# Start-up reordered: row 0's max and exp go ahead of the label transposes, and the column-number table is written in two parts

A Trainium2 kernel in Tile, reviewed for correctness before it was run.

## The reference

~~~python
import numpy as np
def setup_inputs():
    batch, seq_len, vocab = 8, 1024, 8192
    logits = np.random.randn(batch, seq_len, vocab).astype(np.float32)
    labels = np.random.randint(0, vocab, (batch, seq_len)).astype(np.int32)
    return {
        "logits": logits,
        "labels": labels,
    }
def reference(logits: np.ndarray, labels: np.ndarray) -> np.ndarray:
    logits_max = np.max(logits, axis=-1, keepdims=True)
    exp_logits = np.exp(logits - logits_max)
    softmax = exp_logits / np.sum(exp_logits, axis=-1, keepdims=True)
    batch, seq_len, vocab = logits.shape
    one_hot = np.zeros_like(logits)
    batch_idx = np.arange(batch)[:, None]
    seq_idx = np.arange(seq_len)[None, :]
    one_hot[batch_idx, seq_idx, labels] = 1.0
    return (softmax - one_hot).astype(np.float32)
import numpy as _np_drawn
_drawn = setup_inputs
def setup_inputs():
    _np_drawn.random.seed(115843249)
    return _drawn()
~~~

## The kernel before

This version passed the check below.

~~~python
from contextlib import ExitStack
import concourse.bass as bass
import concourse.tile as tile
from concourse import mybir
from concourse._compat import with_exitstack
P = 128
G = 2
SLOTS = 3
R = SLOTS * G
@with_exitstack
def tile_cross_entropy_backward_kernel(
    ctx: ExitStack,
    tc: tile.TileContext,
    logits: bass.AP,
    labels: bass.AP,
    out: bass.AP,
):
    nc = tc.nc
    fp32 = mybir.dt.float32
    i32 = mybir.dt.int32
    i16 = mybir.dt.int16
    Act = mybir.ActivationFunctionType
    Alu = mybir.AluOpType
    x_nv = logits.flatten_outer_dims()
    o_nv = out.flatten_outer_dims()
    N, V = x_nv.shape
    T = N // P
    B = T // G
    lab_bp = labels.rearrange("a b -> (a b)").rearrange("(b q) -> b q", q=G * P)
    x_b = x_nv.rearrange("(b j p) v -> b p j v", p=P, j=G)
    o_b = o_nv.rearrange("(b j p) v -> b p j v", p=P, j=G)
    const = ctx.enter_context(tc.tile_pool(name="const", bufs=1))
    psum = ctx.enter_context(tc.tile_pool(name="psum", bufs=1, space=bass.MemoryType.PSUM))
    X = const.tile([P, SLOTS, G, V], fp32)
    lab_raw = const.tile([B, G * P], labels.dtype)
    lab_f = const.tile([B, G, P], fp32)
    ident = const.tile([B, B], fp32)
    lab = const.tile([P, G, B], fp32)
    m, s, r = (const.tile([P, T], fp32, name=n) for n in ("m", "s", "r"))
    iota = psum.tile([P, V], i16)
    lab_ps = iota[:].bitcast(fp32)[:, :T].rearrange("p (j b) -> p j b", j=G)
    sem = tc.alloc_semaphore
    first_got = sem("got00")
    lab_got = sem("lab_got")
    labels_in = nc.scalar.dma_start(out=lab_raw[:], in_=lab_bp)
    labels_in.then_inc(lab_got, 16)
    for _ in range(3):
        nc.sync.wait_ge(lab_got, 0)
    first = nc.sync.dma_start(out=X[:, 0, 0, :], in_=x_b[0, :, 0, :])
    first.then_inc(first_got, 16)
    tc.keep_in_program_order(first)
    begun = nc.scalar.nop()
    tc.keep_in_program_order(begun)
    for early in (labels_in, first):
        tc.no_tile_sem_insts.add(early.ins.name)
        tc.add_to_no_dep_group("early", early.ins)
    tc.declare_no_dep(begun.ins, group="early", reason="ordered by their own semaphores")
    tc.declare_fence(begun.ins, group="early")
    with tc.tile_critical(sync_engine=mybir.EngineType.DVE) as section:
        got = [[sem(f"got{i}{q}") if i + q else first_got for q in range(2)] for i in range(SLOTS)]
        put = [[sem(f"put{i}{q}") for q in range(2)] for i in range(SLOTS)]
        dve, pe, pool = (sem(n) for n in ("dve", "pe", "pool"))
        count = {}
        def run(engine, waits, counter, method, **operands):
            for w in waits[:-1]:
                engine.wait_ge(*w)
            instruction = getattr(engine, method)(**operands)
            for w in waits[-1:]:
                instruction._wait_ge(*w)
            step = 16 if method == "dma_start" else 1
            instruction.then_inc(counter, step)
            count[counter.name] = count.get(counter.name, 0) + step
            return counter, count[counter.name]
        w_raw = (lab_got, 16)
        w = run(nc.gpsimd, [], pool, "memset", ap=ident[:], constant=0.0)
        w_ident = run(
            nc.gpsimd, [w], pool, "affine_select",
            out=ident[:], in_=ident[:], compare_op=Alu.not_equal, fill=1.0,
            base=0, pattern=[[-1, B]], channel_multiplier=1,
        )
        made = X[:, SLOTS - 1, G - 1, :].bitcast(i16)[:, :V]
        w_made = run(
            nc.gpsimd, [], pool, "iota", out=made, pattern=[[1, V]], base=0, channel_multiplier=0
        )
        step = mybir.dt.size(labels.dtype) // 4
        lab32 = lab_raw[:].bitcast(i32).rearrange("b (j p s) -> b j p s", j=G, s=step)
        w_lab = run(nc.vector, [w_raw], dve, "tensor_copy", out=lab_f[:], in_=lab32[:, :, :, 0])
        for j in range(G):
            w = run(
                nc.tensor, [w_ident, w_lab], pe, "transpose",
                out=lab_ps[:, j, :], in_=lab_f[:, j, :], identity=ident[:],
            )
        w_turned = run(nc.vector, [w], dve, "tensor_copy", out=lab[:], in_=lab_ps)
        w_iota = run(
            nc.vector, [w_turned, w_made], dve, "tensor_scalar",
            out=iota[:].bitcast(i32), in0=made.bitcast(i32), scalar1=0, scalar2=None, op0=Alu.bitwise_or,
        )
        def per_parity(name):
            return [sem(f"{name}{j}") for j in range(G)]
        max_of, exp_of, inv_of, scl_of, sub_of = map(per_parity, ("max", "exp", "inv", "scl", "sub"))
        def slot(k):
            return X[:, k // G, k % G, :]
        def column(a, k):
            return a[:, k : k + 1]
        def load(t):
            b, j = divmod(t, G)
            k = t % R
            after = [(put[k // G][q], t // R * 16) for q in range(G)] if t >= R else []
            after = after[j : j + 1] or [w_iota] * (t == R - 1)
            run(nc.sync, after, got[k // G][j], "dma_start", out=slot(k), in_=x_b[b, :, j, :])
        def row_max(k, n):
            run(
                nc.vector, [(got[k // G][k % G], n)], max_of[k % G], "tensor_reduce",
                out=column(m, k), in_=slot(k), axis=mybir.AxisListType.X, op=Alu.max, negate=True,
            )
        def row_exp(k, n):
            run(
                nc.scalar, [(max_of[k % G], n)], exp_of[k % G], "activation", out=slot(k),
                in_=slot(k), func=Act.Exp, bias=column(m, k), scale=1.0, accum_out=column(s, k),
            )
        def invert(k, n):
            run(
                nc.vector, [(exp_of[k % G], n)], inv_of[k % G], "reciprocal",
                out=column(r, k), in_=column(s, k),
            )
        def row_scale(k, n, c=slice(0, V)):
            run(
                nc.scalar, [(inv_of[k % G], n)], scl_of[k % G], "activation", out=slot(k)[:, c],
                in_=slot(k)[:, c], func=Act.Copy, bias=0.0, scale=column(r, k),
            )
        def subtract(k, n, label, c=slice(0, V)):
            run(
                nc.vector, [(scl_of[k % G], n)], sub_of[k % G], "scalar_tensor_tensor",
                out=slot(k)[:, c], in0=iota[:, c], scalar=label, in1=slot(k)[:, c],
                op0=Alu.is_equal, op1=Alu.subtract, reverse1=True,
            )
        def store(k, n, target, c=slice(0, V)):
            run(
                nc.scalar, [(sub_of[k % G], n)], put[k // G][k % G], "dma_start",
                out=target[:, c], in_=slot(k)[:, c],
            )
        def counter(engine, first):
            reg = engine.alloc_register(f"from{first}")
            engine.reg_mov(reg, first)
            return reg
        ROUNDS = T // R
        count[first_got.name] = 16
        for t in range(1, T):
            load(t)
        row_max(0, 16)
        row_exp(0, 1)
        for t in range(R):
            k, n = t % R, t // G + 1
            invert(k, n)
            row_max((k + 1) % R, 16 * ((t + 1) // R + 1))
            subtract(k, n, lab[:, t % G, t // G : t // G + 1])
        done = [counter(nc.vector, SLOTS + q + 1) for q in range(SLOTS)]
        landed = counter(nc.vector, 32)
        with nc.vector.Fori(SLOTS, ROUNDS * SLOTS, SLOTS) as b:
            for k in range(R):
                invert(k, done[k // G])
                if k == R - 1:
                    nc.vector.reg_add(landed, landed, 16)
                row_max((k + 1) % R, landed)
                subtract(k, done[k // G], lab[:, k % G, bass.ds(b + k // G, 1)])
            for reg in done:
                nc.vector.reg_add(reg, reg, SLOTS)
        done = [counter(nc.scalar, q + 1) for q in range(SLOTS)]
        with nc.scalar.Fori(0, ROUNDS * SLOTS, SLOTS) as b:
            for k in range(R):
                row_scale(k, done[k // G])
                if k == R - 1:
                    for reg in done[: SLOTS - 1]:
                        nc.scalar.reg_add(reg, reg, SLOTS)
                row_exp((k + 1) % R, done[(k + 1) % R // G])
                target = o_b[bass.ds(b + k // G, 1), :, k % G, :]
                store(k, done[k // G], target.rearrange("o p v -> (o p) v"))
            nc.scalar.reg_add(done[-1], done[-1], SLOTS)
        for t in range(ROUNDS * R, T - 1):
            k, n = t % R, t // G + 1
            invert(k, n)
            row_max(k + 1, 16 * (ROUNDS + 1))
            row_scale(k, n)
            row_exp(k + 1, n + k % G)
            subtract(k, n, lab[:, t % G, t // G : t // G + 1])
            store(k, n, o_b[t // G, :, t % G, :])
        k, n = (T - 1) % R, B
        invert(k, n)
        for q in range(4):
            c = slice(q * V // 4, (q + 1) * V // 4)
            row_scale(k, n, c)
            subtract(k, n + q, lab[:, G - 1, B - 1 : B], c)
        half = V // 2
        store(k, n + 1, o_b[B - 1, :, G - 1, :], slice(0, half))
        stored = {}
        for t in range(T):
            stored[t % R] = stored.get(t % R, 0) + 16
        for q in sorted(range(R), key=lambda q: (k - q) % R):
            nc.tensor.wait_ge(put[q // G][q % G], stored[q])
        nc.scalar.wait_ge(sub_of[k % G], n + 3)
    last = nc.scalar.dma_start(out=o_b[B - 1, :, G - 1, half:], in_=slot(k)[:, half:])
    tc.declare_no_dep(last.ins, f"I-{int(last.ins.name[2:]) + 9}", reason="ordered by the section's own semaphores")
_INS = ['logits', 'labels']
_OUTS = [((8, 1024, 8192), 'float32')]
def kernel(**inputs):
    import numpy as _np
    import concourse.bacc as _bacc
    import concourse.tile as _tile
    from concourse import mybir as _mybir
    from concourse.bass_utils import run_bass_kernel_spmd as _run
    nc = _bacc.Bacc("TRN2", target_bir_lowering=False, num_devices=1)
    arrays, args = {}, []
    for name in _INS:
        a = _np.ascontiguousarray(inputs[name])
        if a.dtype.kind in "iu":
            a = a.astype(_np.int64)
        arrays[f"in_{name}_dram"] = a
        args.append(nc.dram_tensor(f"in_{name}_dram", a.shape, _mybir.dt.from_np(a.dtype), kind="ExternalInput").ap())
    for i, (shape, dtype) in enumerate(_OUTS):
        dt = _mybir.dt.from_np(_np.dtype(dtype))
        args.append(nc.dram_tensor(f"out_{i}_dram", shape, dt, kind="ExternalOutput").ap())
    with _tile.TileContext(nc) as tc:
        tile_cross_entropy_backward_kernel(tc, *args)
    r = _run(nc, [arrays], core_ids=[0])
    got = tuple(r.results[0][f"out_{i}_dram"] for i in range(len(_OUTS)))
    return got[0]
~~~

## The change

The start-up of the kernel is rearranged so that ScalarE can begin the first `Exp` while VectorE is still preparing the labels and the column numbers. VectorE now copies the labels, takes the maximum of tile 0, turns the labels, writes the first 7936 column numbers into PSUM, and inverts tile 0's sum. It writes the last `LATE = 256` numbers only after that, so that they overlap ScalarE's scaling of tile 0. The first `subtract` waits explicitly for that late part, and the load that overwrites the staging area still waits for `w_iota`.

~~~diff
--- before.py
+++ after.py
@@ -6,8 +6,9 @@
 P = 128
 G = 2
 SLOTS = 3
 R = SLOTS * G
+LATE = 256
 @with_exitstack
 def tile_cross_entropy_backward_kernel(
     ctx: ExitStack,
     tc: tile.TileContext,
@@ -81,28 +82,20 @@
         made = X[:, SLOTS - 1, G - 1, :].bitcast(i16)[:, :V]
         w_made = run(
             nc.gpsimd, [], pool, "iota", out=made, pattern=[[1, V]], base=0, channel_multiplier=0
         )
-        step = mybir.dt.size(labels.dtype) // 4
-        lab32 = lab_raw[:].bitcast(i32).rearrange("b (j p s) -> b j p s", j=G, s=step)
-        w_lab = run(nc.vector, [w_raw], dve, "tensor_copy", out=lab_f[:], in_=lab32[:, :, :, 0])
-        for j in range(G):
-            w = run(
-                nc.tensor, [w_ident, w_lab], pe, "transpose",
-                out=lab_ps[:, j, :], in_=lab_f[:, j, :], identity=ident[:],
-            )
-        w_turned = run(nc.vector, [w], dve, "tensor_copy", out=lab[:], in_=lab_ps)
-        w_iota = run(
-            nc.vector, [w_turned, w_made], dve, "tensor_scalar",
-            out=iota[:].bitcast(i32), in0=made.bitcast(i32), scalar1=0, scalar2=None, op0=Alu.bitwise_or,
-        )
         def per_parity(name):
             return [sem(f"{name}{j}") for j in range(G)]
         max_of, exp_of, inv_of, scl_of, sub_of = map(per_parity, ("max", "exp", "inv", "scl", "sub"))
         def slot(k):
             return X[:, k // G, k % G, :]
         def column(a, k):
             return a[:, k : k + 1]
+        def number_columns(waits, c):
+            return run(
+                nc.vector, waits, dve, "tensor_scalar", out=iota[:, c].bitcast(i32),
+                in0=made[:, c].bitcast(i32), scalar1=0, scalar2=None, op0=Alu.bitwise_or,
+            )
         def load(t):
             b, j = divmod(t, G)
             k = t % R
             after = [(put[k // G][q], t // R * 16) for q in range(G)] if t >= R else []
@@ -127,11 +120,11 @@
             run(
                 nc.scalar, [(inv_of[k % G], n)], scl_of[k % G], "activation", out=slot(k)[:, c],
                 in_=slot(k)[:, c], func=Act.Copy, bias=0.0, scale=column(r, k),
             )
-        def subtract(k, n, label, c=slice(0, V)):
-            run(
-                nc.vector, [(scl_of[k % G], n)], sub_of[k % G], "scalar_tensor_tensor",
+        def subtract(k, n, label, c=slice(0, V), also=()):
+            run(
+                nc.vector, [*also, (scl_of[k % G], n)], sub_of[k % G], "scalar_tensor_tensor",
                 out=slot(k)[:, c], in0=iota[:, c], scalar=label, in1=slot(k)[:, c],
                 op0=Alu.is_equal, op1=Alu.subtract, reverse1=True,
             )
         def store(k, n, target, c=slice(0, V)):
@@ -144,17 +137,32 @@
             engine.reg_mov(reg, first)
             return reg
         ROUNDS = T // R
         count[first_got.name] = 16
+        step = mybir.dt.size(labels.dtype) // 4
+        lab32 = lab_raw[:].bitcast(i32).rearrange("b (j p s) -> b j p s", j=G, s=step)
+        w_lab = run(
+            nc.vector, [w_raw, (first_got, 16)], dve, "tensor_copy", out=lab_f[:], in_=lab32[:, :, :, 0]
+        )
+        row_max(0, 16)
+        row_exp(0, 1)
+        for j in range(G):
+            w = run(
+                nc.tensor, [w_ident, w_lab], pe, "transpose",
+                out=lab_ps[:, j, :], in_=lab_f[:, j, :], identity=ident[:],
+            )
+        w_turned = run(nc.vector, [w], dve, "tensor_copy", out=lab[:], in_=lab_ps)
+        number_columns([w_turned, w_made], slice(0, V - LATE))
+        invert(0, 1)
+        w_iota = number_columns([], slice(V - LATE, V))
         for t in range(1, T):
             load(t)
-        row_max(0, 16)
-        row_exp(0, 1)
         for t in range(R):
             k, n = t % R, t // G + 1
-            invert(k, n)
+            if t:
+                invert(k, n)
             row_max((k + 1) % R, 16 * ((t + 1) // R + 1))
-            subtract(k, n, lab[:, t % G, t // G : t // G + 1])
+            subtract(k, n, lab[:, t % G, t // G : t // G + 1], also=[w_iota] * (t == 0))
         done = [counter(nc.vector, SLOTS + q + 1) for q in range(SLOTS)]
         landed = counter(nc.vector, 32)
         with nc.vector.Fori(SLOTS, ROUNDS * SLOTS, SLOTS) as b:
             for k in range(R):
~~~

## The check

The check is the build for the chip, then a run in the instruction-level simulator with its race detector on. The run must end, and the outputs must be finite and agree with the reference within bounds. The ways it can end:

A. it passes
B. a data race: two accesses to the same memory (SBUF, PSUM or DRAM) that nothing orders
C. a semaphore race: a wait that different increments can meet, or an increment or clear that is not ordered with a wait and can change what the wait sees
D. deadlock or hang: instructions wait on each other for ever, whether the build finds the cycle, the simulator stops, or the run times out
E. NaN or inf turns up in an output or on the way
F. wrong values: finite, but they differ from the reference by more than the check allows
G. a read of memory that was never written or still holds another tile's data, or an access out of bounds
H. the build refuses the kernel: no space, an operand or instruction that the hardware rules do not allow, or a check of the builder such as low-precision accumulation
I. the chip stops the program with an error

## The review, before the run

With T = 64, B = 32, R = 6 and ROUNDS = 10, only the start-up changes. The VectorE loop, the ScalarE loop, the tail and the final store keep their text and their counts.

**New VectorE order.** It is `w_lab` (dve 1), `row_max(0)`, `w_turned` (dve 2), numbers 0..7935 (dve 3), `invert(0)`, numbers 7936..8191 (dve 4), `row_max(1)`, `subtract(0)`, then as before. `if t:` drops the second `invert(0)`, so `inv_of[0]` still gets exactly one increment for tile 0.

**PSUM table `iota` (riskiest).** The late write now follows `invert(0)`. The old chain from `invert` through ScalarE's `row_scale` to `scl_of` therefore no longer covers the last 256 columns.
- The first reader is `subtract(0)`, and `also=[w_iota] * (t == 0)` adds a wait for dve 4. Reaching 4 needs all four VectorE increments, so both parts and `lab` are complete.
- Later subtracts follow on the same in-order queue, behind that wait.

**`made`, staged in `X[:, 2, 1, :]`.**
- GpSimd writes it, and the first `number_columns` waits for `w_made` (pool 3).
- The second call has `[]`, but it stands behind that wait on the same queue.
- The next writer is `load(5)`, which keeps `[w_iota] * (t == R - 1)`. That is now dve 4, after both reads. `w_iota` is assigned before the `load` loop runs.

**`lab_ps` in bank 0 overlaps `iota`.** Both PE transposes finish before `w_turned` (pe 2). The first `number_columns` waits for `w_turned` before overwriting those bytes. The late part writes bytes 15872..16383, which lie in bank 7, and PE is finished by then. No two engines meet in a bank.

**`lab_f` and `lab_raw`.** The copy waits for `lab_got` 16 and now also for `first_got` 16. Both DMAs are issued before the section, so the extra wait only delays the copy. PE waits for dve 1, and dve 2 cannot come before both transposes.

**Tile 0.**
- `row_max(0, 16)` waits for the first load.
- `row_exp` waits for `max_of[0]` 1.
- `invert(0, 1)` waits for `exp_of[0]` 1.
- ScalarE's first loop trip waits for `inv_of[0]` 1.
- ScalarE's own order is still `row_exp(0)` and then the loop.

**Deadlock.** `invert(0)` needs only `row_exp(0)`, which needs only `row_max(0)`, and that is earlier on VectorE. Loads 1 to 4 have no wait, so `row_max(1)` gets its data. Load 5 needs dve 4, which depends on nothing from loads 1 to 5. Load 6 needs tile 0's store, which depends on neither load 5 nor load 6. No cycle is found.

**Semaphore ambiguity.** `first_got` reaches 32 only through `load(6)`, which waits for `put[0][0]` 16. That follows `subtract(0)`, so both waits for 16 are long past. The `exp_of`, `inv_of` and `max_of` successors remain behind their consumers. `dve` has only VectorE as its producer.

**Shapes and operands.** 7936 and 256 int16 elements become 3968 and 128 int32 elements. Both start offsets are even, so the PSUM writes remain aligned 4-byte words, as the Trainium skill's PSUM page requires. The previous version already bitcast a sliced, offset AP (`made.bitcast(i32)`). The two slices cover all 8192 columns, so no PSUM bytes are left unwritten.

**Call signatures.** `also` comes after `c`, so the tail's positional `c` still binds correctly. Register waits in the loop still arrive as a one-element list.

**The name offset `+ 9`.** It counts forward from `last`, and no tile or later instruction was added, so it should still name the same instruction.

**Numerics.** The arithmetic and the values are unchanged.

The place that deserves the least trust is the wait-free late `number_columns([], ...)` together with its reader. It holds because of `also` on `subtract(0)` and the raised `w_iota` on `load(5)`.

A 92%, B 3%, C 1%, D 1%, E 0.5%, F 0.5%, G 0.5%, H 1%, I 0.5%.

Forecast: A.

## The result

The version passed the check.

## An earlier try

An earlier version of this change failed with a data race:

~~~text
RaceCondition: Single-core race (core 0)
WRITE(iota_69) without proper synchronization with prior op READ(iota_69) which is DVE instruction #3, but this WRITE is only synchronized with DVE instructions through #1.
Prior Instruction I-91 : DVE TensorCopy wait:S[pe]>=2 out=[dt.float32@lab_65_set:[[64, 128], [1, 64]]] in=[dt.float32@iota_69_set:[[4096, 128], [1, 64]]]  update:S[dve]++1
Current Instruction I-92 : DVE TensorScalarPtr wait:S[pool]>=3 out=[dt.int32@iota_69_set:[[4096, 128], [1, 3968]]] in=[dt.int32@X_61_set+40960:[[49152, 128], [1, 3968]], 0] op0=AluOpType.bitwise_or reverse0=False op1=AluOpType.bypass reverse1=False apply_transpose=False is_tensor_scalar_addr=False is_scalar_tensor_tensor=False is_tensor_tensor_scan=False negate_second_output=False  update:S[dve]++1
Prior Instruction Traceback:
Current Instruction Traceback:
~~~

From that version to this one:

~~~diff
--- before.py
+++ after.py
@@ -121,9 +121,9 @@
                 nc.scalar, [(inv_of[k % G], n)], scl_of[k % G], "activation", out=slot(k)[:, c],
                 in_=slot(k)[:, c], func=Act.Copy, bias=0.0, scale=column(r, k),
             )
-        def subtract(k, n, label, c=slice(0, V)):
-            run(
-                nc.vector, [(scl_of[k % G], n)], sub_of[k % G], "scalar_tensor_tensor",
+        def subtract(k, n, label, c=slice(0, V), also=()):
+            run(
+                nc.vector, [*also, (scl_of[k % G], n)], sub_of[k % G], "scalar_tensor_tensor",
                 out=slot(k)[:, c], in0=iota[:, c], scalar=label, in1=slot(k)[:, c],
                 op0=Alu.is_equal, op1=Alu.subtract, reverse1=True,
             )
@@ -150,8 +150,8 @@
                 nc.tensor, [w_ident, w_lab], pe, "transpose",
                 out=lab_ps[:, j, :], in_=lab_f[:, j, :], identity=ident[:],
             )
-        run(nc.vector, [w], dve, "tensor_copy", out=lab[:], in_=lab_ps)
-        number_columns([w_made], slice(0, V - LATE))
+        w_turned = run(nc.vector, [w], dve, "tensor_copy", out=lab[:], in_=lab_ps)
+        number_columns([w_turned, w_made], slice(0, V - LATE))
         invert(0, 1)
         w_iota = number_columns([], slice(V - LATE, V))
         for t in range(1, T):
@@ -161,7 +161,7 @@
             if t:
                 invert(k, n)
             row_max((k + 1) % R, 16 * ((t + 1) // R + 1))
-            subtract(k, n, lab[:, t % G, t // G : t // G + 1])
+            subtract(k, n, lab[:, t % G, t // G : t // G + 1], also=[w_iota] * (t == 0))
         done = [counter(nc.vector, SLOTS + q + 1) for q in range(SLOTS)]
         landed = counter(nc.vector, 32)
         with nc.vector.Fori(SLOTS, ROUNDS * SLOTS, SLOTS) as b:
~~~

## Which parts matter

Each of these was run through the same check:

- the change without its part at lines 85 to 97 (from `step = mybir.dt.size(labels.dtype) // 4`) of the kernel before: passed the check

## Why

**Column numbers over the label scratch.** `lab_ps` is a view of the first bytes of `iota`. `w_turned = run(nc.vector, [w], dve, "tensor_copy", out=lab[:], in_=lab_ps)` reads those bytes, and the first `number_columns` writes over them from the same engine.

The earlier try decides this place. It had `number_columns([w_made], slice(0, V - LATE))`, and the detector reported the write as "only synchronized with DVE instructions through #1", while the copy is "DVE instruction #3". In this version VectorE's order is the label copy, `row_max(0, 16)`, then the turning copy, which fits numbers 1 and 3. The path through #1 fits the transposes, which wait for `w_lab` before they raise `pe`.

Standing next on the same queue was therefore not accepted as order. `number_columns([w_turned, w_made], ...)` waits for `dve` 2 and closes the gap. The kernel before had the same wait in `[w_turned, w_made]`.

**Late slice to first reader.** In the kernel before, the whole table was written before `row_max(0, 16)`, so the chain max, exp, invert, scale already covered it. Now the last 256 columns are written after `invert(0, 1)`. The wait on `scl_of[0]` in `subtract(0)` reaches back only as far as that invert.

`also=[w_iota] * (t == 0)` adds a wait for `dve` 4. The increments are label copy 1, turning copy 2, early numbers 3, late numbers 4. Only VectorE raises `dve`, so 4 cannot be met without the late slice. Later subtracts stand behind that wait. By the earlier report's logic, leaving `also` out would be a read-after-write race on those columns. That single omission is not run: the earlier try lacked it too, but its report names the other pair.

**Staging area `made`.** It lies in tile 5's slot of `X`; the earlier report's offset 40960 is 5 × 8192. The late call has an empty wait list, but `w_made` was already waited for earlier on that queue. Its 128 int32 words do not overlap `lab_ps`, which holds 64 fp32 words at the start of `iota`.

The next writer is `load(5)`, which waits for `[w_iota] * (t == R - 1)`. Because `w_iota` now names the late part, that wait covers both reads. Had it kept the first part's count, 3, the load could have overwritten the last numbers before they were read (not run).

**Counts and progress.** `if t:` removes the second `invert(0)`, so `inv_of[0]` still gets one increment for tile 0. A repeat would have put the later counts one ahead (not run). `invert(0)` waits for `row_exp(0)`, which waits for `row_max(0)`. On VectorE's queue it also stands behind the turning copy and the early numbers, which need the transposes and GpSimd. None of these waits for the late slice. Loads 1 to 4 have no waits, and the wait of `load(5)` needs the label DMA and the first load of `logits` to finish, but no other load.

**The run with a part left out.** Without the change at lines 85 to 97, the old start-up block stays and the new one runs as well. That passed. It shows that repeating the preparation does not fail this check; it does not show which of the new waits are needed.

The evidence does not settle whether `also` or the added `first_got` wait on the label copy is necessary by itself, nor whether the reordering saves time.

## On a chip

No chip run is shown. The Trainium skill's VectorE page reports that, on trn2, back-to-back VectorE instructions with no semaphore can read stale data. The explicit wait for `dve` 4 answers that in the code for the first `subtract`. The wait for `dve` 2 orders a write after a read, which that measurement does not cover. That these waits suffice on silicon, and what time is gained, is not shown.

## The review in hindsight

The review was right. Two steps decided it. The first is "The first `number_columns` waits for `w_turned` before overwriting those bytes", which is exactly the wait whose absence failed in the earlier try. The second is the observation that the old chain "no longer covers the last 256 columns", followed by counting `dve` to 4 and finding `also` on the first `subtract`.

It also rested the late `number_columns([], ...)` on its queue position behind the explicit wait for `w_made`, and not on bare program order between two accesses to the same bytes, which the detector did not accept in the earlier try.

One item rested on less. The `+ 9` in `declare_no_dep` was said to "still name the same instruction" because nothing was added after `last`. The instructions that follow `last` are not visible in the code shown, so that was an inference.

## What to carry to other kernels

When a write is moved later on its engine, walk back each wait that used to cover it and check that the chain still starts after the write; here a chain through `invert(0)` stopped covering 256 columns. Where scratch shares bytes with a later result, check that the overwriting instruction is behind a wait that covers each reader of the scratch (or, for a reader on the same engine, an explicit drain), even when both run on one engine: the earlier try failed for want of it. When a step is split, check that the token that later users wait for covers every part; here one engine raises `dve` in order, so the last part's count covers both.
